# A change to a kernel

A Trainium2 kernel in raw Bass. Each change is traced through the code before it is run; then its result is given, and at the end why.

## The inputs

From the reference program:

~~~python
D_MODEL = 1024
BATCH = 1
SEQ = 512
DEPTH = 2
HEAD_DIM = 64
ROPE_THETA = 10000.0
EPS = 1e-6
NEG_INF = -1e30
Q_BLOCK = 128
MLA_HEADS = 8
MLA_Q_RANK = 256
MLA_KV_RANK = 128
MLA_NOPE_DIM = 64
MLA_ROPE_DIM = 32
MLA_V_DIM = 64
DIL_PATTERNS = ((128, 1), (512, 4), (2048, 16))
DIL_HEADS_PER_GROUP = 4
DIL_HEADS = DIL_HEADS_PER_GROUP * len(DIL_PATTERNS)
BAND_BLOCK = 128
NA_HEADS = 8
NA_KH = 8
NA_KW = 16
GRID_W = 64
N_BRANCH = 3
D_FF = -(-(8 * D_MODEL) // (3 * 256)) * 256
A_COLS = MLA_Q_RANK + MLA_KV_RANK + MLA_ROPE_DIM
B_COLS = 3 * DIL_HEADS * HEAD_DIM
C_COLS = 3 * NA_HEADS * HEAD_DIM
G_COLS = N_BRANCH * D_MODEL
IN_COLS = A_COLS + B_COLS + C_COLS + G_COLS
IN_SPLITS = (MLA_Q_RANK, MLA_Q_RANK + MLA_KV_RANK, A_COLS, A_COLS + B_COLS, A_COLS + B_COLS + C_COLS)
A_OUT = MLA_HEADS * MLA_V_DIM
B_OUT = DIL_HEADS_PER_GROUP * HEAD_DIM
C_OUT = NA_HEADS * HEAD_DIM
ATTN_W = D_MODEL // 2
N_Q_HEADS = ATTN_W // HEAD_DIM
N_KV_HEADS = N_Q_HEADS // 4
def setup_inputs(seed=0):
    out = dict(first_inputs(seed))
    for name, value in second_inputs(seed + 1).items():
        if name != "x":
            out[name + "_2"] = value
    return out
def setup_inputs(seed=0):
    import zlib
    import numpy as np
    out = dict(_drawn_inputs(seed))
    spreads = {}
    factors = {'g_mix': 8.0,
     'g_q': 8.0,
     'g_kv': 8.0,
     'rpb': 4.804,
     'g_ffn': 5.306,
     'g_final': 5.468,
     'b_ada_2': 8.0,
     'q_gain_2': 8.0,
     'k_gain_2': 8.0,
     'ln_b_2': 3.899}
    for name, (base, spread) in spreads.items():
        noise = np.random.default_rng([zlib.crc32(name.encode()), seed]).standard_normal(out[name].shape)
        drawn = base * np.exp(spread * noise) if base else spread * noise
        out[name] = __import__('jax').numpy.asarray(drawn.astype(out[name].dtype))
    for name, factor in factors.items():
        out[name] = (out[name] * factor).astype(out[name].dtype)
    return out
~~~

## The kernel

This version passes the check below. Parts that the changes do not touch are left out, as marked.

~~~python
from contextlib import ExitStack, contextmanager
import numpy as np
import concourse.bass as bass
from concourse import mybir
F32 = mybir.dt.float32
F32R = mybir.dt.float32r
ALU = mybir.AluOpType
ACT = mybir.ActivationFunctionType
AX_X = mybir.AxisListType.X
P = 128
T = 512
D = 1024
DC = D // P
DEPTH = 2
NQB = T // P
HALF_T = T // 2 + 2
HD = 64
EPS = 1e-6
LN_EPS = 1e-5
NEG = -1e30
THETA = 10000.0
# ... lines 22 to 25 left out
A_SCALE = (NOPE + ROPE) ** -0.5
# ... lines 27 to 56 left out
    def next(self, n=1):
        self.k += n
        return self.base + self.k
    def now(self):
        return self.base + self.k
# ... lines 62 to 64 left out
        before = [(c.base, c.k) for c, _ in counts]
# ... lines 66 to 72 left out
def build(nc, d):
    ctx = ExitStack()
    with ctx:
# ... lines 76 to 83 left out
        def own(name, shape, dt=F32):
            return at(name, shape, room(4 * int(np.prod(shape[1:]))), dt)
        TILE = 4 * T
# ... lines 87 to 97 left out
        s32 = at("s32", [P, DC, T], scr)
# ... lines 99 to 107 left out
        cvy = at("cvy", [P, T], scr + 10 * TILE)
# ... lines 109 to 121 left out
        lnsq = at("lnsq", [P, DC, T], hd)
# ... lines 123 to 135 left out
        prob = own("prob", [P, 2, 768])
        pt = own("pt", [P, 2, 768])
# ... lines 138 to 148 left out
        rope = own("rope", [P, 2, T])
# ... lines 150 to 155 left out
        k_rest = [at("k_rest0", [P, T], places[10], F32R), at("k_rest1", [P, T], tab_at, F32R)]
        cst = own("cst", [P, 2 * P + 4])
        ident, perm16 = cst[:, 0:P], cst[:, P:2 * P]
        ones, headsel = cst[:, 2 * P:2 * P + 1], cst[:, 2 * P + 2:2 * P + 4]
        v1_all = own("v1_all", [P, DEPTH + 1, N_V1])
        v1 = own("v1", [P, N_V1])
# ... lines 162 to 167 stand in the diff
        mod_all = own("mod_all", [P, DEPTH, ADA_UNITS])
        var = own("var", [P, 40])
        std = own("std", [P, 40])
        rs = own("rs", [P, 40])
        nt = own("nt", [P, 40])
        negmax = own("negmax", [P, 4])
        rhead = own("rhead", [P, 8])
        den = own("den", [P, 2, 8])
        rden = own("rden", [P, 8])
        one = own("one", [P, 1])
        inv = own("inv", [P, 2], F32R)
        inv_d, inv_p = inv[:, 0:1].bitcast(F32), inv[:, 1:2].bitcast(F32)
        dummy = own("dummy", [P, 32])
        rdens = own("rdens", [P, T])
        ring_g = [*ring_3, rdens[:]]
        out_b, out_c = rdens[:, B_HEADS * HD:], flat[:, 4 * C_WIN:]
        ps = [ctx.enter_context(nc.psum_tensor(f"ps{b}", [P, T], F32)) for b in range(8)]
        def sem(name):
            return ctx.enter_context(nc.semaphore(name))
# ... lines 187 to 192 left out
        bank_free = [sem(f"bank_free{b}") for b in range(2)]
# ... lines 194 to 199 left out
        sq_ready = sem("sq_ready")
        sum_ready = sem("sum_ready")
        mean_done = sem("mean_done")
        pair_ready = sem("pair_ready")
        nsum_done = sem("nsum_done")
        var_ready = sem("var_ready")
        std_ready = sem("std_ready")
# ... lines 207 to 212 stand in the diff
        gl_ready = sem("gl_ready")
        silu_ready = sem("silu_ready")
        ff_ready = sem("ff_ready")
        ln_ready = sem("ln_ready")
        post_done = sem("post_done")
# ... lines 218 to 270 left out
        in_v1, in_cst, in_tab, in_fmix = sem("in_v1"), sem("in_cst"), sem("in_tab"), sem("in_fmix")
# ... lines 272 to 274 left out
        dve_step = sem("dve_step")
# ... lines 276 to 286 left out
        VA_DVE = NQB - VA_ACT
        UNITS_1 = (73, 72)
        AT_C = 16
        sqa = [ada_acc[:, 0, 0:T], ada_acc[:, 0, T:2 * T], ada_acc[:, 1, 0:T]]
        N_TAB = 5
        WARM = 18
# ... lines 293 to 299 stand in the diff
            split_n = [Count(), Count()]
            ud_n, ada_n = [Count(1), Count(1)], [Count(), Count()]
            ln_n, kv_n, rope_n, pb_n = Count(), Count(), Count(), Count()
            def load(s, src, cols=UNIT, wait=True):
                if wait:
                    sp.wait_ge(split[s], split_n[s].next())
# ... lines 306 to 314 left out
            with repeat(sp, DEPTH, [(split_n[0], UNITS_1[0]), (split_n[1], UNITS_1[1]), (rope_n, 3),
# ... lines 316 to 363 left out
            sp.wait_ge(in_rope, 16 * (DEPTH + 1))
# ... lines 365 to 394 left out
        def _(pool):
            land_n, hi_n = [Count(), Count()], Count()
            done_n = [Count(), Count()]
            step_n, sq_n, ln_n, s_n, rhead_n = Count(), Count(), Count(), Count(), Count()
            pb_land_n, pb_done_n = Count(), Count()
            def cut(s, cols=UNIT):
                pool.wait_ge(landed[s], land_n[s].next(16))
                n = done_n[s].next()
                for first, free, made in ((0, half_used[s], half_split[s]), (HALF, unit_done[s], split[s])):
# ... lines 404 to 408 left out
                    pool.tensor_tensor(wlo[:, s, r], raw[:, s, r], whi[:, s, r].bitcast(F32),
                                       ALU.subtract).then_inc(made, 1)
            def cut_pb():
                pool.wait_ge(pb_landed, pb_land_n.next(16))
                pool.wait_ge(pb_done, pb_done_n.next())
                pool.tensor_tensor(whi_pb[:], raw_pb[:], one[:, 0:1].to_broadcast([P, 2 * P]), ALU.mult).then_inc(hi_made, 1)
                pool.wait_ge(hi_made, hi_n.next())
                pool.tensor_tensor(wlo_pb[:], raw_pb[:], whi_pb[:].bitcast(F32), ALU.subtract).then_inc(pb_split, 1)
            mk_n = Count()
            def ada(parts):
                for third, first, end in parts:
# ... lines 420 to 422 left out
                    for c in range(first, end):
# ... lines 424 to 428 left out
                        else:
                            pool.tensor_tensor(raw[:, s, :], raw[:, s, :], factor, ALU.mult).then_inc(ada_step, 1)
                            pool.wait_ge(ada_step, step_n.next())
                            pool.tensor_tensor(acc, acc, raw[:, s, :], ALU.add).then_inc(ada_used[s], 1)
            def pair_sums(src, ready, count):
                for c in range(0, DC - 2, 2):
                    pool.wait_ge(ready, count.next(2))
                    pool.tensor_tensor(lnsq[:, c], src[:, c], src[:, c + 1], ALU.add).then_inc(pair_ready, 1)
                count.next(2)
            def centre_far():
                pool.wait_ge(mean_kept, mk_n.next())
                for c in range(NEAR, DC):
                    pool.tensor_tensor(s32[:, c, :], x[:, c, :], cvu[:], ALU.subtract).then_inc(far_centred, 1)
# ... lines 442 to 446 left out
            with repeat(pool, DEPTH, [(land_n[0], (UNITS_1[0] + 12) * 16), (land_n[1], (UNITS_1[1] + 12) * 16),
# ... lines 448 to 456 left out
                pool.wait_ge(in_tab, 16 * N_TAB)
# ... lines 458 to 465 left out
                        for k in range(4):
                            cut(k % 2)
                        cut_pb()
                pairs(DC // 2)
                for part, n in enumerate(FF_PARTS):
# ... lines 471 to 483 stand in the diff
                    share = ring_g[i % len(ring_g)]
                    pool.wait_ge(rhead_ready, rhead_n.next())
                    pool.tensor_tensor(share, share, rhead[:, i % 8:i % 8 + 1].to_broadcast([P, T]),
                                       ALU.mult).then_inc(pn_ready, 1)
                cut(1)
                pairs(DC // 2 - 1)
                sq_n.next(DC)
            centre_far()
        @block.tensor
        def _(pe):
# ... lines 494 to 496 left out
            sum_n, rs_n, h_n, pair_n, gl_n = Count(), Count(), Count(), Count(), Count()
# ... lines 498 to 520 left out
            def unit(s, n, moving, rest, m=P, each=None, halfway=None, bank=None):
                if bank is None:
                    pe.wait_ge(bank_free[s], free_n[s].next())
# ... lines 524 to 553 left out
            def token_sums(chunks, bank=6, col=0, waits=None, first=True, last=True):
                for c, src in enumerate(chunks):
                    if waits:
                        pe.wait_ge(*waits[c])
                    for blk in range(NQB):
                        done = nc.tensor.matmul(ps[bank][:, col + blk:col + blk + 1], src[:, blk * P:(blk + 1) * P],
                                                ones, start=(first and c == 0 and blk == 0),
                                                stop=(last and c == len(chunks) - 1), skip_group_check=True)
                return done
            def spread(vals, col, bank):
                for blk in range(NQB):
                    last = nc.tensor.matmul(ps[bank][:, blk * P:(blk + 1) * P],
                                            vals[:, col + blk:col + blk + 1].to_broadcast([P, P]), ident,
                                            start=True, stop=True)
                return last
            def square_sums():
                pe.wait_ge(in_cst, 16)
                return token_sums([sq_sum[:]], waits=[(sum_ready, sum_n.next())])
            def spread_rs(bank=7):
                pe.wait_ge(rs_ready, rs_n.next())
                spread(rs, 0, bank).then_inc(rsb_done, 1)
# ... lines 575 to 667 left out
            with repeat(pe, DEPTH, [(split_n[0], UNITS_1[0]), (split_n[1], UNITS_1[1]), (free_n[0], 55), (free_n[1], 55),
# ... lines 669 to 673 left out
                h_hi, h_lo = h[:, 0:DC], h[:, DC:2 * DC]
# ... lines 675 to 677 left out
                square_sums().then_inc(nsum_done, 1)
# ... lines 679 to 686 left out
                def v_units(pairs_of_v, starts, banks, outputs=None, fill=lambda k: None, bank_read=lambda: None):
                    def turn_v(s):
                        pe.wait_ge(bank_free[s], free_v[s].next())
# ... lines 690 to 729 left out
                unit(0, DC, h_hi, h_lo, halfway=lambda: token_sums(sqa[2:3], bank=7).then_inc(nsum_done, 1))
                pe.wait_ge(fin_done, fin_n.now() + 2)
                pe.wait_ge(b_split, bs_n.next(2))
                pe.wait_ge(rs_ready, rs_n.next())
                spread(rs, AT_C, 6)
                spread(rs, AT_C + NQB, 7).then_inc(rsb_done, 1)
# ... lines 736 to 805 left out
                spread(rs, 0, 5).then_inc(rsb_done, 1)
# ... lines 807 to 821 left out
                pe.wait_ge(bank_free[1], free_n[1].now() + 1)
# ... lines 823 to 828 left out
                def c_scores(b, hh, bank):
                    if b == 0 and hh in (4, 6):
                        pe.wait_ge(bank_free[hh // 2 - 2], free_n[hh // 2 - 2].now() + 1)
# ... lines 832 to 848 left out
                with repeat(pe, DC // 2, [(split_n[0], 4), (split_n[1], 4), (gl_n, 6), (pr_n, 6), (pb_n, 2)]):
                    for e in range(2):
                        for k in range(4):
# ... lines 852 to 855 left out
                            if k < 3:
                                pe.wait_ge(gl_ready, gl_n.next())
                                tiles(k, s, DC, h_hi, h_lo).then_inc(unit_done[s], 1)
# ... lines 859 to 869 left out
                for part, n in enumerate(FF_PARTS):
                    if part == 0:
                        unit(0, DC, h_hi, h_lo, each=chunk_by_chunk(h_ready, h_n, DC), bank=2)
                        unit(1, DC, h_hi, h_lo, halfway=lambda: square_sums().then_inc(nsum_done, 1), bank=3)
# ... lines 874 to 881 left out
            sq_n = Count(SQ_1)
            def keep_clock(passes):
                for _ in range(passes):
                    nc.tensor.matmul(ps[2][:], inv[:, 0:1].to_broadcast([P, P]), y[:, 0, :], start=True, stop=True)
            def chunk_sums(src, ready, count):
                pair, done = pair_n.now(), count.now()
                pair_n.next(3)
                count.next(DC)
                return ([(lnsq[:, 2 * i], pair_ready, pair + i + 1) for i in range(3)]
                        + [(src[:, c], ready, done + c + 1) for c in (DC - 2, DC - 1)])
            def mean_of(parts, bank, column=inv_d, between=()):
                for i, (part, sm, count) in enumerate(parts):
                    if i < len(between):
                        keep_clock(between[i])
                    pe.wait_ge(sm, count)
                    last = nc.tensor.matmul(ps[bank][:], column.to_broadcast([P, P]), part, start=(i == 0),
                                            stop=(i == len(parts) - 1))
                last.then_inc(mean_done, 1)
            def norm_of_squares(between):
                parts = chunk_sums(lnsq, sq_ready, sq_n)
                for i, (part, sm, count) in enumerate(parts):
                    if i < len(between):
                        keep_clock(between[i])
                    sums = token_sums([part], bank=4, waits=[(sm, count)], first=(i == 0), last=(i == len(parts) - 1))
                sums.then_inc(nsum_done, 1)
                keep_clock(6)
                pe.wait_ge(rs_ready, rs_n.next())
                spread(rs, 0, 7).then_inc(rsb_done, 1)
            ln_n = Count()
# ... lines 911 to 927 stand in the diff
                keep_clock(6)
                h_n.next(DC)
                def head_sums(t):
                    pe.wait_ge(bank_free[t % 2], free_0[t % 2] + t // 2 + 1)
                    for blk in range(NQB):
                        last = nc.tensor.matmul(ps[6][:, 10 * blk + 2 * t:10 * blk + 2 * t + 2],
                                                sqt[:, t, blk * P:(blk + 1) * P], headsel, start=True, stop=True)
                    return last
                free_0 = [free_n[s].now() + 1 for s in range(2)]
                two_units(DC, h_hi, h_lo, chunk_by_chunk(h_ready, h_n, DC), (2, 3))
                for t in range(2, 6):
                    unit(t % 2, DC, h_hi, h_lo)
# ... lines 940 to 942 left out
                unit(0, DC, h_hi, h_lo)
                head_sums(4).then_inc(nsum_done, 1)
                pe.wait_ge(bank_free[1], free_0[1] + 3)
# ... lines 946 to 948 left out
                unit(1, DC, h_hi, h_lo)
                pairs(3, DC, h_hi, h_lo)
                pe.wait_ge(rs_ready, rs_n.next())
                def q_spread(t):
                    for blk in range(NQB):
                        for e in range(2):
                            col = 10 * blk + 2 * t + e
                            last = nc.tensor.matmul(ps[2 + t % 2][HD * e:HD * e + HD, blk * P:(blk + 1) * P],
                                                    rs[:, col:col + 1].to_broadcast([P, HD]), ident,
# ... lines 958 to 978 left out
                def channel_transforms():
                    pe.wait_ge(rope_in, 32)
                    for i in range(8):
                        t, blk = i // 4, i % 4
# ... lines 983 to 990 left out
                def gates_read():
                    pe.wait_ge(ch_used, chu_n.next(2))
                    for b in range(2):
                        pe.wait_ge(bank_free[b], free_n[b].now() + 1)
# ... lines 995 to 1026 left out
                token_sums([lnsq[:, 0]], bank=6, last=False)
                pe.wait_ge(bank_free[1], free_n[1].now() + 1)
                nc.tensor.matmul(ps[5][:], inv_d.to_broadcast([P, P]), x[:, DC - 1, :], start=False,
                                 stop=True).then_inc(mean_done, 1)
                token_sums([x[:, DC - 1, :]], bank=4, first=False)
                pe.wait_ge(sq_ready, sq_n.next(DC))
                token_sums([lnsq[:, DC - 1]], bank=6, first=False).then_inc(nsum_done, 1)
                nc.tensor.matmul(ps[3][:], inv_d.to_broadcast([P, P]), tmp[2], start=True, stop=False)
                nc.tensor.matmul(ps[3][:], inv_d.to_broadcast([P, P]), x[:, DC - 1, :], start=False,
                                 stop=True).then_inc(mean_twin, 1)
                keep_clock(2)
                pe.wait_ge(rs_ready, rs_n.next())
                spread(rs, 0, 7).then_inc(rsb_done, 1)
        @block.scalar
        def _(act):
            ud_n = [Count(1), Count(1)]
            free_n = [Count(1), Count(1)]
            var_n, hn_n, fin_n, post_n, gl_n, ff_n = Count(), Count(), Count(), Count(), Count(3), Count()
# ... lines 1045 to 1048 left out
            def copy_out(s, dst, src, scale=1.0, func=ACT.Copy, m=P):
                act.wait_ge(unit_done[s], ud_n[s].next())
                nc.scalar.activation(dst, src, func, scale=scale).then_inc(bank_free[s], 1)
            def root(cols, first=0):
                act.wait_ge(var_ready, var_n.next())
                nc.scalar.activation(std[:, first:first + cols], var[:, first:first + cols], ACT.Sqrt).then_inc(std_ready, 1)
            def lead_of(c, gain):
# ... lines 1056 to 1066 stand in the diff
                t_n.next(n)
                ahead = max(2, len(ring) - 1)
                chunks = cols // P
                def expo(i):
                    act.wait_ge(nm_ready, nm_n.next())
                    qb, hh = i // n_heads, i % n_heads
                    nc.scalar.activation(ring[i % len(ring)], src(i), ACT.Exp, bias=negmax[:, i % 4:i % 4 + 1],
                                         scale=1.0, accum_out=den[:, qb % 2, hh:hh + 1]).then_inc(p_ready, 1)
# ... lines 1075 to 1111 left out
            for t, name in ((tab_a, "tab_a"), (mask_b, "mask_b"), (cvec, "cvec"),
                            (gfin, "gfin"), (v2_all, "v2")):
                act.dma_start(t[:], d[name]).then_inc(in_tab, 16)
            with repeat(act, DEPTH, [(ud_n[0], UNITS_1[0]), (ud_n[1], UNITS_1[1]), (free_n[0], 55), (free_n[1], 55), (var_n, 3),
                                     (post_n, 10), (fin_n, 22), (proj_n, 8), (c_n, 3), (kv_n, KV_STEPS - 1), (nm_n, 80),
                                     (t_n, 80), (on_n, 12), (r_n, 12), (gl_n, 3 * DC), (m_n, DC), (ff_n, FF_TILES)]):
                def rope_tiles(scale, times):
                    with repeat(act, times, [(ud_n[0], 1), (ud_n[1], 1), (fin_n, 2)]):
                        for s in range(2):
                            act.wait_ge(fin_done, fin_n.next())
                            act.wait_ge(unit_done[s], ud_n[s].next())
                            for half in range(4):
                                to, frm = 32 * half, 32 * (half ^ 1)
                                last = nc.scalar.activation(ps[4 + s][to:to + 32, :], ps[s][frm:frm + 32, :], ACT.Copy,
                                                            scale=scale)
# ... lines 1127 to 1138 left out
                def latent(u):
                    act.wait_ge(unit_done[u % 2], ud_n[u % 2].next())
                    nc.scalar.activation(c3[:, u, :], ps[u % 2][:], ACT.Copy)
                    nc.scalar.activation(sqa[u], ps[u % 2][:], ACT.Square).then_inc(bank_free[u % 2], 1)
# ... lines 1143 to 1172 left out
                for i, bank in ((2, 3), (3, 4), (6, 7), (7, 1)):
                    act.wait_ge(proj_done, proj_n.now() + i + 1)
                    pair = i % 2 + i // 4 * 2
                    nc.scalar.activation(qa_[0:NOPE, 2 * pair, :], ps[bank][0:NOPE, :], ACT.Copy)
                    nc.scalar.activation(qa_[0:NOPE, 2 * pair + 1, :], ps[bank][NOPE:P, :], ACT.Copy).then_inc(nope_got, 1)
                proj_n.next(8)
                for pair in range(K_PAIRS):
# ... lines 1180 to 1182 left out
                    nc.scalar.activation(ka_[0:NOPE, 2 * pair + 1, :], ps[bank][NOPE:P, :], ACT.Copy,
                                         scale=A_SCALE).then_inc(kv_got, 1)
# ... lines 1185 to 1208 left out
                next_input(v1[:, DC:2 * DC])
                root(NQB)
                for part, n in enumerate(FF_PARTS):
                    with repeat(act, n, [(ud_n[0], 1), (ud_n[1], 1), (free_n[0], 1), (free_n[1], 1), (ff_n, 1)]) as j:
                        ud_n[0].next()
                        ud_n[1].next()
                        act.wait_ge(bank_free[0], free_n[0].next())
                        nc.scalar.activation(prob[:, 0, 0:T], tmp[1], ACT.Silu).then_inc(silu_ready, 1)
                        free_n[1].next()
                        act.wait_ge(ff_ready, ff_n.next())
                        nc.scalar.activation(y[:, bass.ds(j, 1), :].rearrange("p a t -> p (a t)"), tmp[0],
                                             ACT.Copy).then_inc(mhi_ready, 1)
                    for s in range(2):
# ... lines 1222 to 1235 stand in the diff
                    act.wait_ge(hn_ready, hn_n.next())
                    nc.scalar.activation(h[:, c, :], s32[:, c, :], ACT.Identity,
                                         bias=mod_all[:, lay, c:c + 1]).then_inc(hhi_ready, 1)
                for t, bank in enumerate((2, 3, 0, 1, 0)):
                    act.wait_ge(unit_done[t % 2], ud_n[t % 2].next())
                    nc.scalar.activation(qk2[:, t, :], ps[bank][:], ACT.Copy)
                    nc.scalar.activation(sqt[:, t, :], ps[bank][:], ACT.Square).then_inc(bank_free[t % 2], 1)
                copy_out(1, prob[:, 0, 0:T], ps[1][:])
                root(40)
# ... lines 1245 to 1264 left out
                def split_y2(t):
                    act.wait_ge(y2_ready, y2_n.next())
                    nc.scalar.activation(y[:, 4 + t, :], (cvy, ytmp, cvu, cvy)[t][:], ACT.Copy).then_inc(y2hi_ready, 1)
# ... lines 1268 to 1282 left out
                for m in range(DC):
                    act.wait_ge(bank_free[m % 2], free_n[m % 2].next())
                    if m == 0:
                        act.wait_ge(hn_ready, hn_n.next())
                    nc.scalar.activation(lnsq[:, m, :], x[:, m, :], ACT.Square).then_inc(sq_ready, 1)
# ... lines 1288 to 1290 left out
                for c in range(DC):
                    act.wait_ge(hn_ready, hn_n.next())
# ... lines 1293 to 1295 left out
        def _(dve):
# ... lines 1297 to 1299 left out
            nsum_n, std_n, rsb_n, hhi_n, rb_n = Count(), Count(), Count(), Count(), Count()
            post_n, proj_n, ch_n, fin_n = Count(10 * DEPTH), Count(), Count(), Count()
            s_n, t_n, o_n, p_n, r_n, yhi_n, bias_n = Count(), Count(), Count(), Count(), Count(), Count(), Count()
            adone_n, sq_n, pair_n, ln_n = Count(), Count(), Count(), Count()
# ... lines 1304 to 1307 left out
            def step(instruction):
                instruction.then_inc(dve_step, 1)
                dve.wait_ge(dve_step, st_n.next())
            def roots(cols, first=0, signal=True):
                r = slice(first, first + cols)
                dve.wait_ge(std_ready, std_n.next())
                step(nc.vector.reciprocal(rs[:, r], std[:, r]))
                step(nc.vector.tensor_tensor(nt[:, r], rs[:, r], rs[:, r], ALU.mult))
                step(nc.vector.scalar_tensor_tensor(out=nt[:, r], in0=nt[:, r], scalar=-0.5,
                                                    in1=var[:, r], op0=ALU.mult, op1=ALU.mult))
                last = nc.vector.scalar_tensor_tensor(out=rs[:, r], in0=nt[:, r], scalar=1.5, in1=rs[:, r],
                                                      op0=ALU.add, op1=ALU.mult)
                last.then_inc(rs_ready, 1) if signal else step(last)
# ... lines 1321 to 1323 left out
            def x_norm(cols):
                dve.wait_ge(nsum_done, nsum_n.next())
                variance(6, cols, 0, D, EPS).then_inc(var_ready, 1)
                roots(cols)
            def token_scale(bank):
                dve.wait_ge(rsb_done, rsb_n.next())
# ... lines 1330 to 1332 left out
            def rest(c, gain):
                dve.wait_ge(hhi_ready, hhi_n.next())
                nc.vector.scalar_tensor_tensor(out=h[:, DC + c, :], in0=x[:, c, :], scalar=gain[:, c:c + 1],
                                               in1=h[:, c, :].bitcast(F32), op0=ALU.mult, op1=ALU.subtract).then_inc(h_ready, 1)
            def square(c):
                dve.wait_ge(sq_ready, sq_n.next())
                if c > 0:
                    to = sq_sum[:] if c == DC - 1 else s32[:, 0, :]
                    added = nc.vector.tensor_tensor(to, s32[:, 0, :], s32[:, c, :], ALU.add)
                    added.then_inc(sum_ready, 1) if c == DC - 1 else step(added)
# ... lines 1343 to 1345 left out
            def add_x(first, m):
                chunk = x[:, bass.ds(m, 1), :].rearrange("p a t -> p (a t)")
                dve.wait_ge(unit_done[first], ud_n[first].next())
                nc.vector.tensor_tensor(chunk, ps[first][:], chunk, ALU.add).then_inc(bank_free[first], 1)
                free_n[first].next()
            def attention(n_heads, cols, maximum, move_pt, y_out, ring, slots, o_banks, out, r_bank, gated=False, between=None,
# ... lines 1352 to 1367 left out
                for i in range(n + 3):
# ... lines 1369 to 1406 left out
                    if i > 2 and (i - 2) % n_heads == 0:
# ... lines 1408 to 1410 left out
                        nc.vector.tensor_tensor(lo_, src, hi_.bitcast(F32), ALU.subtract).then_inc(y_ready, 1)
# ... lines 1412 to 1423 left out
            dve.wait_ge(sq_ready, sq_n.next(DC))
            nc.vector.tensor_reduce(sq_sum[:], s32[:].rearrange("p c t -> p t c"), AX_X, ALU.add).then_inc(sum_ready, 1)
            with repeat(dve, DEPTH, [(st_n, STEPS_1), (ud_n[0], UNITS_1[0]), (ud_n[1], UNITS_1[1]), (free_n[0], 55), (free_n[1], 55),
# ... lines 1427 to 1437 left out
                def b_rope(dst, first, times, scale=1.0):
                    with repeat(dve, times, [(free_n[0], 1), (free_n[1], 1), (swap_n[0], 1), (swap_n[1], 1),
                                             (turned_n, 2)]) as j:
                        for s in range(2):
                            dve.wait_ge(swapped[s], swap_n[s].next())
                            nc.vector.scalar_tensor_tensor(out=tmp[s], in0=ps[s][:], scalar=scale, in1=rope[:, 0, :],
                                                           op0=ALU.mult, op1=ALU.mult).then_inc(bank_free[s], 1)
                            nc.vector.tensor_tensor(ps[4 + s][:], ps[4 + s][:], rope[:, 1, :], ALU.mult).then_inc(half_turned, 1)
                            dve.wait_ge(bank_free[s], free_n[s].next())
                            dve.wait_ge(half_turned, turned_n.next())
                            to = dst[:, bass.ds(2 * j + (first + s), 1), :].rearrange("p a (f i) -> p (a i) f", f=4)
                            nc.vector.tensor_tensor(to, ps[4 + s][:].rearrange("p (i f) -> p i f", f=4),
                                                    tmp[s].rearrange("p (i f) -> p i f", f=4),
                                                    ALU.add).then_inc(fin_done, 1)
                def b_rest(src, lead, to):
                    dve.wait_ge(blead_ready, bl_n.next())
                    for hh in range(B_HEADS):
                        r = slice(HD * (hh % 2), HD * (hh % 2) + HD)
                        place, half = to(hh)
                        last = nc.vector.tensor_tensor(y[HD * half:HD * half + HD, place, :], src[r, hh // 2, :],
                                                       y[r, lead + hh, :].bitcast(F32), ALU.subtract)
# ... lines 1459 to 1465 left out
                for hh in range(B_HEADS):
                    zero = HD * (1 - hh % 2)
                    nc.vector.memset(y[zero:zero + HD, B_KREST[hh], :].bitcast(F32), 0.0)
                b_rest(kb_, B_K, lambda hh: (B_KREST[hh], hh % 2))
                b_rope(kb_, 4, 1)
# ... lines 1471 to 1476 stand in the diff
                                        ALU.mult).then_inc(bank_free[1], 1)
                free_n[1].next()
                def two(tile, first):
                    return tile[:, first:first + 2 * NQB].rearrange("p (a b) -> p a b", a=2)
                def for_both(tile):
                    return tile[:, 0:NQB].unsqueeze(1).to_broadcast([P, 2, NQB])
                dve.wait_ge(nsum_done, nsum_n.next())
                nc.vector.tensor_scalar(var[:, AT_C:AT_C + NQB], ps[6][:, 0:NQB], 1.0 / Q_RANK, None, ALU.mult)
                nc.vector.tensor_scalar(var[:, AT_C + NQB:AT_C + 2 * NQB], ps[7][:, 0:NQB], 1.0 / KV_RANK, None, ALU.mult)
                step(nc.vector.tensor_tensor(rs2[:], rs[:, 0:NQB], rs[:, 0:NQB], ALU.mult))
                step(nc.vector.tensor_tensor(two(var, AT_C), two(var, AT_C), for_both(rs2), ALU.mult))
                nc.vector.tensor_scalar(var[:, AT_C:AT_C + 2 * NQB], var[:, AT_C:AT_C + 2 * NQB], EPS, None,
                                        ALU.add).then_inc(var_ready, 1)
                roots(2 * NQB, AT_C, signal=False)
                nc.vector.tensor_tensor(two(rs, AT_C), two(rs, AT_C), for_both(rs), ALU.mult).then_inc(rs_ready, 1)
                dve.wait_ge(bank_free[1], free_n[1].now())
                step(nc.vector.tensor_tensor(krt[64:96, :], krt[64:96, :], prob_3[64:96, 0:T], ALU.add))
                nc.vector.scalar_tensor_tensor(out=krt[64:96, :], in0=krt[64:96, :], scalar=A_SCALE, in1=rsb[64:96, :],
                                               op0=ALU.mult, op1=ALU.mult)
                dve.wait_ge(rsb_done, rsb_n.next())
# ... lines 1497 to 1503 left out
                def v_scaled(times, order):
                    with repeat(dve, times, [(ud_n[0], 1), (ud_n[1], 1), (fin_n, 2)]):
                        for s in range(2):
# ... lines 1507 to 1510 left out
                            nc.vector.tensor_tensor(to, frm, by, ALU.mult).then_inc(bank_free[s], 1)
# ... lines 1512 to 1556 left out
                nc.vector.tensor_tensor(mod_all[:, bass.ds(lay, 1), :], ps[3][:, 0:ADA_UNITS].unsqueeze(1),
                                        v2_all[:, bass.ds(lay, 1), 0:ADA_UNITS], ALU.add).then_inc(mod_got, 1)
                dve.wait_ge(bias_in, bias_n.next(16))
                def c_queries(first):
                    for t in range(2):
# ... lines 1562 to 1564 left out
                        nc.vector.scalar_tensor_tensor(out=to, in0=frm, scalar=HD_SCALE, in1=by, op0=ALU.mult,
                                                       op1=ALU.mult).then_inc(bank_free[t], 1)
                def c_keys(first):
                    for t in range(2):
# ... lines 1569 to 1574 left out
                        last.then_inc(bank_free[t], 1)
# ... lines 1576 to 1588 left out
                with repeat(dve, DC // 2, [(ud_n[0], 4), (ud_n[1], 4), (sig_n, 6), (pr_n, 6), (mhi_n, 2), (st_n, 2), (pb_n, 2)]) as j:
                    for e in range(2):
# ... lines 1591 to 1604 left out
                        nc.vector.tensor_tensor(t1, t1, t2, ALU.add).then_inc(m_ready, 1)
                        dve.wait_ge(mhi_ready, mhi_n.next())
                        nc.vector.tensor_tensor(mg[:, bass.ds(2 * j + (DC + e), 1), :].rearrange("p a t -> p (a t)"), t1,
                                                mg[:, bass.ds(2 * j + e, 1), :].rearrange("p a t -> p (a t)").bitcast(F32),
                                                ALU.subtract).then_inc(mg_ready, 1)
# ... lines 1610 to 1626 left out
                def feed_forward(j, banks):
                    dve.wait_ge(unit_done[0], ud_n[0].next())
                    nc.vector.tensor_tensor(tmp[1], ps[banks[0]][:], rsb[:], ALU.mult).then_inc(bank_free[0], 1)
                    dve.wait_ge(unit_done[1], ud_n[1].next())
                    nc.vector.tensor_tensor(tmp[2], ps[banks[1]][:], rsb[:], ALU.mult).then_inc(bank_free[1], 1)
# ... lines 1632 to 1635 left out
                    dve.wait_ge(bank_free[1], free_n[1].next())
                    nc.vector.tensor_tensor(tmp[0], tmp[2], prob[:, 0, 0:T], ALU.mult).then_inc(ff_ready, 1)
                    dve.wait_ge(mhi_ready, mhi_n.next())
                    nc.vector.tensor_tensor(y[:, bass.ds(j + 8, 1), :].rearrange("p a t -> p (a t)"), tmp[0],
                                            y[:, bass.ds(j, 1), :].rearrange("p a t -> p (a t)").bitcast(F32),
                                            ALU.subtract).then_inc(mg_ready, 1)
                for part, n in enumerate(FF_PARTS):
# ... lines 1643 to 1649 left out
                        residual()
                    else:
                        residual_and_input(gnext[:])
            scales = mod_all[:, :, DC:3 * DC]
            nc.vector.tensor_scalar(scales, scales, 1.0, None, ALU.add).then_inc(mod_ready, 1)
            mean_n, far_n = Count(), Count()
# ... lines 1656 to 1684 stand in the diff
                dve.wait_ge(rsb_done, rsb_n.next())
                for c in range(DC + 2):
                    if c < DC:
                        nc.vector.scalar_tensor_tensor(out=s32[:, c, :], in0=s32[:, c, :], scalar=mod[:, DC + c:DC + c + 1],
                                                       in1=ps[7][:], op0=ALU.mult, op1=ALU.mult).then_inc(hn_ready, 1)
                    if c >= 2:
                        dve.wait_ge(hhi_ready, hhi_n.next())
                        nc.vector.scalar_tensor_tensor(out=h[:, DC + c - 2, :], in0=s32[:, c - 2, :],
                                                       scalar=mod[:, c - 2:c - 1], in1=h[:, c - 2, :].bitcast(F32),
                                                       op0=ALU.add, op1=ALU.subtract).then_inc(h_ready, 1)
                if lay == 0:
# ... lines 1696 to 1705 stand in the diff
                dve.wait_ge(post_done, post_n.next())
                nc.vector.tensor_copy(v2[:], ps[7][:].rearrange("p (c e) -> p c e", e=P)).then_inc(fin_done, 1)
                def q_rest(t):
                    dve.wait_ge(qhi_ready, qhi_n.next())
                    for g in range(2):
                        r, other = slice(HD * g, HD * g + HD), slice(HD * (1 - g), HD * (1 - g) + HD)
# ... lines 1712 to 1716 left out
                        last = nc.vector.tensor_tensor(lo_, qk2[r, t, :], hi_.bitcast(F32), ALU.subtract)
                    last.then_inc(q_split, 1)
                conv_out = (cvy[:], ytmp[:])
                def convolution(t):
                    w = [vec[:, 42 + 3 * t + j:43 + 3 * t + j] for j in range(3)]
                    out = conv_out[t]
                    step(nc.vector.tensor_tensor(cvu[:], aux[:, 4 + t, :], aux[:, 2 + t, :], ALU.mult))
                    step(nc.vector.tensor_scalar(out, cvu[:], w[1], None, ALU.mult))
                    step(nc.vector.scalar_tensor_tensor(out=out[:, 1:T], in0=cvu[:, 0:T - 1], scalar=w[0],
                                                        in1=out[:, 1:T], op0=ALU.mult, op1=ALU.add))
                    step(nc.vector.scalar_tensor_tensor(out=out[:, 0:T - 1], in0=cvu[:, 1:T], scalar=w[2],
                                                        in1=out[:, 0:T - 1], op0=ALU.mult, op1=ALU.add))
                    step(nc.vector.tensor_tensor(out, out, aux[:, 6 + t, :], ALU.mult))
                for t in range(6):
                    if t == 2:
                        for s in range(2):
                            dve.wait_ge(bank_free[s], free_n[s].now() + 7)
# ... lines 1734 to 1740 left out
                    if t >= 1:
# ... lines 1742 to 1745 left out
                        nc.vector.tensor_tensor(tile, tile, tmp[t % 2], ALU.add).then_inc(fin_done, 1)
# ... lines 1747 to 1749 left out
                def put_y(t, src):
                    dve.wait_ge(y2hi_ready, y2hi_n.next())
                    nc.vector.tensor_tensor(y[:, 12 + t, :], src, y[:, 4 + t, :].bitcast(F32),
                                            ALU.subtract).then_inc(y2_done, 1)
                for t in range(2):
                    dve.wait_ge(bank_free[t], free_n[t].now() + 10)
# ... lines 1756 to 1758 left out
                def channel_parts(head_factor):
                    for i in range(8):
                        t, blk = i // 4, i % 4
# ... lines 1762 to 1774 left out
                for t in range(2):
# ... lines 1776 to 1778 left out
                    nc.vector.tensor_tensor(fou[:, t, mid + 1:T], ps[2 + t][:, mid - 1:0:-1], odd[:, t, mid - 1:0:-1],
                                            ALU.subtract).then_inc(fou_ready, 1)
# ... lines 1781 to 1789 left out
                for m in range(DC):
# ... lines 1791 to 1797 left out
                    if m >= 2:
                        added = nc.vector.tensor_tensor(tmp[2], x[:, 0, :] if m == 2 else tmp[2], x[:, m - 1, :], ALU.add)
                        added.then_inc(sum_ready, 1) if m == DC - 1 else step(added)
                        dve.wait_ge(sq_ready, sq_0 + m)
                        added = nc.vector.tensor_tensor(lnsq[:, 0, :], lnsq[:, 0, :], lnsq[:, m - 1, :], ALU.add)
                        added.then_inc(sum_ready, 1) if m == DC - 1 else step(added)
# ... lines 1804 to 1806 left out
                    resid.then_inc(bank_free[m % 2], 1)
                    if m == 1:
                        step(nc.vector.tensor_tensor(x[:, 0, :], x[:, 0, :], ps[5][:], ALU.subtract))
                        nc.vector.memset(dummy[:, 13:14], 0.0).then_inc(hn_ready, 1)
# ... lines 1811 to 1814 left out
                dve.wait_ge(nsum_done, nsum_n.next())
# ... lines 1816 to 1818 left out
                nc.vector.tensor_tensor(var[:, first], var[:, first], nt[:, second], ALU.subtract).then_inc(var_ready, 1)
# ... lines 1820 to 1824 left out
                dve.wait_ge(rsb_done, rsb_n.next())
                for c in range(DC):
                    if c >= NEAR:
                        dve.wait_ge(far_centred, far_n.next())
                    nc.vector.scalar_tensor_tensor(out=s32[:, c, :], in0=s32[:, c, :], scalar=vec[:, 24 + c:25 + c],
                                                   in1=ps[7][:], op0=ALU.mult, op1=ALU.mult).then_inc(hn_ready, 1)
def tables():
    f = np.float32
    pos = np.arange(T, dtype=f)
    def angles(dim):
        inv = np.power(f(THETA), -np.arange(0, dim, 2, dtype=f) / f(dim)).astype(f)
# ... lines 1836 to 1843 left out
    inv = (f(1.0) / np.power(f(THETA), np.arange(0, half, 2, dtype=f) / f(half))).astype(f)
# ... lines 1845 to 1861 left out
        first = np.clip(qc - 8, 0, GRID - 16)
# ... lines 1863 to 1880 left out
def kernel(**inputs):
# ... lines 1882 to 1889 left out
    def blocks(first, n, width=P):
# ... lines 1891 to 1925 left out
    arrays = dict(
# ... lines 1927 to 1938 left out
        gfin=column(a["g_final"]), cvec=column(a["c_2"][0]),
# ... lines 1940 to 1949 left out
~~~

## The check

Each version is built for the chip and then run in the instruction-level simulator with its race detector on. The run must end, and the outputs must be finite and agree with the reference within bounds. A version can fail by a data race, a semaphore race, a deadlock, NaN or inf, wrong values, a read of memory that it has not written, or a refusal by the build. The simulator fills memory that was never written with NaN and refuses most reads of bytes that still belong to an earlier tile.

## Change 1, to the kernel above

~~~diff
--- before.py
+++ after.py
@@ -162,6 +162,7 @@
         gnext = own("gnext", [P, DC])
         rs2 = own("rs2", [P, NQB])
         gfin = own("gfin", [P, DC])
+        g_last = own("g_last", [P, 2])
         v2_all = own("v2_all", [P, DEPTH, N_V2])
         qg8 = own("qg8", [P, 1])
         cvec = own("cvec", [P, DC])
@@ -207,6 +208,8 @@
         rs_ready = sem("rs_ready")
         rsb_done = sem("rsb_done")
         hn_ready = sem("hn_ready")
+        usq_ready, fmean_kept = sem("usq_ready"), sem("fmean_kept")
+        USQ_0 = DC * (DEPTH - 1)
         hhi_ready = sem("hhi_ready")
         h_ready = sem("h_ready")
         rsb_ready = sem("rsb_ready")
@@ -293,7 +296,6 @@
         CH_BANKS = (5, 7, 6)
         SQ_1 = DC * (2 * DEPTH + 1)
         EARLY_ADA = 3
-        FIRST_ORDER = [1, 2, 3, 4, 5, 6, 7, 0]
         block = ctx.enter_context(nc.Block())
         @block.sync
         def _(sp):
@@ -471,13 +473,16 @@
                     pairs(n)
                     pairs(DC // 2, n * P)
             sq_n.next(SQ_1)
+            for c in range(0, DC - 2, 2):
+                pool.wait_ge(usq_ready, USQ_0 + c + 2)
+                pool.tensor_tensor(lnsq[:, c], lnsq[:, c], lnsq[:, c + 1], ALU.add).then_inc(pair_ready, 1)
             for lay in range(DEPTH):
                 cut(0)
                 cut(1)
                 if lay > 0:
                     centre_far()
                     pair_sums(x, ln_ready, ln_n)
-                pair_sums(lnsq, sq_ready, sq_n)
+                    pair_sums(lnsq, sq_ready, sq_n)
                 pairs(IN2_UNITS // 2 - 1)
                 cut(0)
                 for i in range(NQB * 8):
@@ -911,17 +916,32 @@
             for lay in range(DEPTH):
                 h_hi, h_lo = h[:, 0:DC], h[:, DC:2 * DC]
                 if lay == 0:
-                    for c in range(DC):
-                        if c == DC - 1:
-                            keep_clock(8)
+                    for c in range(DC - 2):
                         pe.wait_ge(h_ready, h_n.next())
                         nc.tensor.matmul(ps[5][:], inv[:, 0:1].to_broadcast([P, P]), h_hi[:, c, :], start=(c == 0), stop=False)
-                        last = nc.tensor.matmul(ps[5][:], inv[:, 0:1].to_broadcast([P, P]), h_lo[:, c, :], start=False,
-                                                stop=(c == DC - 1))
+                        nc.tensor.matmul(ps[5][:], inv[:, 0:1].to_broadcast([P, P]), h_lo[:, c, :], start=False, stop=False)
+                    h_n.next(2)
+                    for e in range(2):
+                        pe.wait_ge(bank_free[e], free_n[e].now() + 1)
+                        last = nc.tensor.matmul(ps[5][:], g_last[:, e:e + 1].to_broadcast([P, P]), x[:, DC - 2 + e, :],
+                                                start=False, stop=(e == 1))
                     last.then_inc(mean_done, 1)
+                    pair = pair_n.now()
+                    pair_n.next(3)
+                    token_sums([lnsq[:, 2 * i] for i in range(3)], bank=4, last=False,
+                               waits=[(pair_ready, pair + i + 1) for i in range(3)])
+                    token_sums([lnsq[:, c] for c in (DC - 2, DC - 1)], bank=4, first=False, last=False,
+                               waits=[(usq_ready, USQ_0 + c + 1) for c in (DC - 2, DC - 1)])
                     square_sums().then_inc(nsum_done, 1)
-                    norm_of_squares((10, 4, 6))
-                    spread(rs, NQB, 5).then_inc(rsb_done, 1)
+                    pe.wait_ge(fmean_kept, 1)
+                    for blk in range(NQB):
+                        last = nc.tensor.matmul(ps[4][:, NQB + blk:NQB + blk + 1], cvy[0:1, blk * P:(blk + 1) * P],
+                                                ones[0:1, :], start=False, stop=(blk == NQB - 1), skip_group_check=True)
+                    last.then_inc(nsum_done, 1)
+                    keep_clock(6)
+                    pe.wait_ge(rs_ready, rs_n.next())
+                    spread(rs, 0, 7).then_inc(rsb_done, 1)
+                    spread(rs, NQB, 4).then_inc(rsb_done, 1)
                 else:
                     mean_of(chunk_sums(x, ln_ready, ln_n), 3, between=(18, 2, 2))
                     norm_of_squares((16, 2, 2))
@@ -1056,11 +1076,14 @@
                 nc.scalar.activation(h[:, c, :], x[:, c, :], ACT.Copy, scale=gain[:, c:c + 1]).then_inc(hhi_ready, 1)
             def squared(c):
                 nc.scalar.activation(s32[:, c, :], x[:, c, :], ACT.Square).then_inc(sq_ready, 1)
-            def next_input(gain):
+            def next_input(gain, scaled_too=False):
                 for c in range(DC):
                     act.wait_ge(bank_free[c % 2], free_n[c % 2].next())
                     lead_of(c, gain)
                     squared(c)
+                    if scaled_too:
+                        nc.scalar.activation(lnsq[:, c, :], x[:, c, :], ACT.Square,
+                                             scale=gfin[:, c:c + 1]).then_inc(usq_ready, 1)
             def attention(n_heads, cols, src, move_pt, y_out, ring, slots, r_bank, gated=False, between=None, group=2):
                 n = NQB * n_heads
                 t_0 = t_n.now()
@@ -1222,14 +1245,15 @@
                         ud_n[s].next(DC // 2)
                         if part < 2:
                             free_n[s].next(DC // 2)
-                next_input(gnext[:])
+                act.wait_ge(in_tab, 16 * N_TAB)
+                next_input(gnext[:], scaled_too=True)
             for lay in range(DEPTH):
-                for k in range(DC):
-                    act.wait_ge(hn_ready, hn_n.next())
-                    c = FIRST_ORDER[k] if lay == 0 else k
-                    nc.scalar.activation(lnsq[:, k, :], s32[:, c, :], ACT.Square).then_inc(sq_ready, 1)
-                    if lay == 0 and k == 3:
-                        root(NQB, NQB)
+                if lay == 0:
+                    root(NQB, NQB)
+                else:
+                    for c in range(DC):
+                        act.wait_ge(hn_ready, hn_n.next())
+                        nc.scalar.activation(lnsq[:, c, :], s32[:, c, :], ACT.Square).then_inc(sq_ready, 1)
                 root(NQB)
                 act.wait_ge(mod_ready, 1)
                 for c in range(DC):
@@ -1471,6 +1495,7 @@
                 ud_n[0].next(8)
                 free_n[0].next()
                 dve.wait_ge(in_tab, 16 * N_TAB)
+                nc.vector.tensor_scalar(g_last[:], gfin[:, DC - 2:DC], 1.0 / D, None, ALU.mult)
                 dve.wait_ge(unit_done[1], ud_n[1].next(8))
                 nc.vector.tensor_tensor(krt[64:96, :], ps[1][0:32, :], tab_a[0:32, 0, :], ALU.mult)
                 nc.vector.tensor_tensor(prob_3[64:96, 0:T], ps[1][32:64, :], tab_a[32:64, 1, :],
@@ -1656,29 +1681,37 @@
             for lay in range(DEPTH):
                 vec, mod = v2_all[:, lay, :], mod_all[:, lay, :]
                 first, second = slice(0, NQB), slice(NQB, 2 * NQB)
-                def input_chunk(c):
-                    if lay == 0:
-                        return nc.vector.scalar_tensor_tensor(out=s32[:, c, :], in0=x[:, c, :], scalar=gfin[:, c:c + 1],
-                                                              in1=ps[5][:], op0=ALU.mult, op1=ALU.subtract)
-                    return nc.vector.tensor_tensor(s32[:, c, :], x[:, c, :], ps[3][:], ALU.subtract)
+                def final_centred(c):
+                    return nc.vector.scalar_tensor_tensor(out=s32[:, c, :], in0=x[:, c, :], scalar=gfin[:, c:c + 1],
+                                                          in1=ps[5][:], op0=ALU.mult, op1=ALU.subtract)
                 dve.wait_ge(mean_done, mean_n.next())
-                for k in range(DC):
-                    if lay == 0 and k == 3:
-                        dve.wait_ge(nsum_done, nsum_n.next())
-                        nc.vector.tensor_scalar(var[:, second], ps[6][:, first], 1.0 / D, EPS, ALU.mult,
-                                                ALU.add).then_inc(var_ready, 1)
-                    if lay == 0 and k == 5:
-                        roots(NQB, NQB, signal=False)
-                        step(nc.vector.tensor_tensor(rs2[:], rs[:, second], rs[:, second], ALU.mult))
-                    input_chunk(FIRST_ORDER[k] if lay == 0 else k).then_inc(hn_ready, 1)
-                dve.wait_ge(nsum_done, nsum_n.next())
                 if lay == 0:
-                    step(nc.vector.scalar_tensor_tensor(out=var[:, first], in0=ps[4][:, first], scalar=1.0 / D,
-                                                        in1=rs2[:], op0=ALU.mult, op1=ALU.mult))
+                    nc.vector.tensor_copy(cvy[0:1, :], ps[5][0:1, :]).then_inc(fmean_kept, 1)
+                    for c in range(1, 4):
+                        final_centred(c)
+                    dve.wait_ge(nsum_done, nsum_n.next())
+                    nc.vector.tensor_scalar(var[:, second], ps[6][:, first], 1.0 / D, EPS, ALU.mult,
+                                            ALU.add).then_inc(var_ready, 1)
+                    final_centred(4)
+                    roots(NQB, NQB, signal=False)
+                    step(nc.vector.tensor_tensor(rs2[:], rs[:, second], rs[:, second], ALU.mult))
+                    for c in range(5, 7):
+                        final_centred(c)
+                    dve.wait_ge(nsum_done, nsum_n.next())
+                    nc.vector.tensor_scalar(nt[:, first], ps[4][:, second], 1.0, None, ALU.mult)
+                    step(nc.vector.tensor_scalar(var[:, first], ps[4][:, first], 1.0 / D, None, ALU.mult))
+                    step(nc.vector.tensor_tensor(nt[:, first], nt[:, first], nt[:, first], ALU.mult))
+                    step(nc.vector.tensor_tensor(var[:, first], var[:, first], nt[:, first], ALU.subtract))
+                    step(nc.vector.tensor_tensor(var[:, first], var[:, first], rs2[:], ALU.mult))
                     nc.vector.tensor_scalar(var[:, first], var[:, first], LN_EPS, None, ALU.add).then_inc(var_ready, 1)
+                    final_centred(7)
                     roots(NQB, signal=False)
                     nc.vector.tensor_tensor(rs[:, first], rs[:, first], rs[:, second], ALU.mult).then_inc(rs_ready, 1)
+                    step(final_centred(0))
                 else:
+                    for c in range(DC):
+                        nc.vector.tensor_tensor(s32[:, c, :], x[:, c, :], ps[3][:], ALU.subtract).then_inc(hn_ready, 1)
+                    dve.wait_ge(nsum_done, nsum_n.next())
                     nc.vector.tensor_scalar(var[:, first], ps[4][:, first], 1.0 / D, LN_EPS, ALU.mult,
                                             ALU.add).then_inc(var_ready, 1)
                     roots(NQB)
@@ -1696,10 +1729,11 @@
                     dve.wait_ge(rsb_done, rsb_n.next())
                     for c in range(DC):
                         nc.vector.scalar_tensor_tensor(out=x[:, c, :], in0=x[:, c, :], scalar=gfin[:, c:c + 1],
-                                                       in1=ps[5][:], op0=ALU.mult, op1=ALU.mult)
+                                                       in1=ps[4][:], op0=ALU.mult, op1=ALU.mult)
                     dve.wait_ge(rope_in, 32)
                 step(nc.vector.tensor_scalar(qg8[:], vec[:, 40:41], HD_SCALE, None, ALU.mult))
-                sq_n.next(DC)
+                if lay > 0:
+                    sq_n.next(DC)
                 dve.wait_ge(nsum_done, nsum_n.next())
                 variance(6, 40, 0, HD, EPS).then_inc(var_ready, 1)
                 roots(40)
~~~

### Trace

**Step 1. Hunks in order.**
- `g_last` [P,2], 8 bytes per partition.
- New semaphores `usq_ready`, `fmean_kept`; `USQ_0 = 8*(2-1) = 8`. `FIRST_ORDER` removed.
- Pool: three in-place pair adds on `lnsq` before the second part's loop; the `sq_ready` pair sums only for `lay > 0`.
- PE, lay 0: mean into bank 5 from six h chunks and two x chunks; sums into bank 4, with the mean in columns 4..7; spreads to banks 7 and 4.
- ACT: `next_input` may also square `gfin*x` into `lnsq`; at lay 0 no squares of `s32`.
- DVE: writes `g_last`; lay 0 copies the mean to `cvy[0:1]`, computes the variance as a difference, and scales x from bank 4. `sq_n.next(DC)` only for `lay > 0`.

**Step 2. The formula.** Is the variance still the same quantity? Bank 5 holds m = mean(g·x). Bank 4 columns 0..3 hold sum((g·x)²), and columns 4..7 hold m. DVE forms (S/D − m²)·rs2 and adds `LN_EPS`. The removed code took sum((gx−m)²)/D·rs2, the same value. `s32 = gx − m` is then scaled by bank 7, holding `rs[first]*rs[second]`. `g_last = gfin[:,6:8]/D` matches chunks 6 and 7 (`DC - 2 + e`). The difference costs rounding only unless m² is close to S/D. The algebra agrees.

**Step 3. `usq_ready`.** `next_input(..., scaled_too=True)` runs once per layer inside `repeat(act, DEPTH)`: 8 after the first, 16 after the second. Pool waits for 10, 12, 14, so chunks (0,1), (2,3), (4,5) of the second pass. PE waits for 15 and 16 for chunks 6 and 7. ACT is strict FIFO and the only incrementer. The counts fit.

**Step 4. `sq_ready` and `pair_ready`.** Do the four counters stay equal after eight increments vanish? The first part ends at `SQ_1 = 8*5 = 40`. Lay 0 now gives only the m loop's 8, reaching 48. PE at lay 0 does only `sq_n.next(DC)`: 48. Pool does its closing `sq_n.next(DC)`: 48. DVE skips its `next(DC)`. At lay 1 pair sums start at 50 everywhere. `pair_ready` gains 3 at lay 0 as before, and PE takes `pair_n.next(3)`. Closed by the matching conditions.

**Step 5. `hn_ready`, `h_ready`, roots.** DVE drops eight `hn_ready` increments at lay 0 and ACT drops eight `hn_n.next()`; the next eight come from the `mod` scaling. PE waits for six h chunks and calls `h_n.next(2)`, so later counts hold. ACT's later writes of `h[:, c, :]` follow `hn_ready`, which follows `rsb_done` and all the mean matmuls. `var_ready` rises twice and ACT calls `root(NQB, NQB)` then `root(NQB)`; each `roots` waits for its own `std_ready`.

**Step 6. Waits for x chunks 6 and 7.** PE waits `bank_free[e] >= free_n[e].now() + 1`. Elsewhere that expression means that the last unit's bank was evacuated. The residual add is `add_x`, whose x write carries that increment: even chunks on bank 0, odd on bank 1. Chunk 6 is bank 0's last and chunk 7 is bank 1's, so both reads are ordered. This also orders `g_last`, written far earlier on DVE behind `in_tab`, with `step` waits since. ACT's own read of `gfin` is covered by `act.wait_ge(in_tab, 16 * N_TAB)`, five loads, 80.

**Step 7. Bank 4 bits.** `token_sums` starts only on chunk 0, block 0, clearing the whole bank's bits over all four quadrants. The Trainium skill's PSUM page says a matmul without the flag overwrites where the bit is clear, so columns 1..7 overwrite first, and columns 0..3 then accumulate. The mean matmuls use `start=False` on columns 4..7, whose bits are still clear. The stop flag is set only on column 7; the same page says `last_mm` has no effect, and `skip_group_check=True` is passed. The operands are `cvy[0:1, 128]`, stationary with K=1 and M=128, and `ones[0:1, :]`, moving with N=1, both fp32 at partition 0: legal. Output [128,1] gives m per token.

**Step 8. A circular wait?** PE issues the mean, bank 4 sums and `square_sums` (nsum 1), then waits for `fmean_kept`. DVE gives that directly after `mean_done`, before waiting for nsum 1. DVE reaches its second nsum wait after the `std_ready` of root one, which needs only nsum 1. PE's pair waits need Pool, which needs only `usq_ready`. Pool's following `cut(0)`, `cut(1)` come later than before, but PE needs those weights only after this. No cycle.

**Step 9. Spreads and readers of banks 4 and 5.** `spread(rs, NQB, 4)` follows `rs_ready`, which follows both DVE reads of bank 4. Bank 5 is no longer overwritten, which `step(final_centred(0))` needs as it runs after `rs_ready`. DVE waits for two `rsb_done`, for bank 7 and bank 4. Could a later PE write hit bank 4 while DVE scales x? The next printed units use banks 2, 3, 0, 1, with head sums in 6. The bank of `pairs(3, ...)` is not printed.

**Step 10. DVE hazards.** The Vector page warns that the drain does not make a read-after-write safe. `nt[:, first]` is written without a step, but the following `step(var...)` waits on a later instruction of the in-order engine before `nt` is squared. Every var update is stepped. `s32` chunks 1..7 precede later steps, and chunk 0 has its own. Each instruction has at most one PSUM tensor input. PE's read of `cvy` ends before nsum 2, ahead of later `cvy` writers on DVE.

**Step 11. `lnsq` during the residual.** The squares are now written while residual units still read `y`, and in both layers. Does `lnsq` share bytes with `y` or the weights? In the second part ACT writes `lnsq[:, m, :]` between output units, and `keep_clock` reads `y[:, 0, :]` while `lnsq` is live, so `y[:, 0]` at least is separate. `lnsq` sits at `hd`; the head buffers there, any constant kept there across layers and any DMA into it lie in left-out lines. DVE's next-layer `b_rope` writes wait for `swapped[s]`, which ACT presumably raises after its squares; the printed lines show no clash.

**Step 12. `cvy` at `scr + 10*TILE`.** `s32` covers tiles 0..7 of `scr`. Whether `sq_sum` overlaps tile 10 is left out; PE reads it about when `cvy` is written. No printed line shows an overlap.

**Step 13. Weighing.** Counts, bits, formula and order all close. The riskiest new access is the early `lnsq` write in each layer; the closest evidence for it is the second part's m loop writing `lnsq` beside running units. The remaining doubt is aliasing in left-out allocations. The forecast is a pass.

Verdict before the run: it passes the check (chance of passing: 77 in 100).

### Result

The version passed the check.

## Why change 1 passed

A near version failed with a data race:

~~~text
PsumBankConflict: PSUM bank conflict (core 0): PE WRITE(ps5) and the earlier DVE READ(ps5) both use PSUM bank 5, partitions 0-31, and nothing orders them: the earlier instruction is DVE instruction #1184 and engine PE is only synchronized with DVE instructions through #1183.
[cut]
~~~

From that version to this one:

~~~diff
--- before.py
+++ after.py
@@ -942,5 +942,5 @@
                     pe.wait_ge(rs_ready, rs_n.next())
                     spread(rs, 0, 7).then_inc(rsb_done, 1)
-                    spread(rs, NQB, 5).then_inc(rsb_done, 1)
+                    spread(rs, NQB, 4).then_inc(rsb_done, 1)
                 else:
                     mean_of(chunk_sums(x, ln_ready, ln_n), 3, between=(18, 2, 2))
@@ -1730,5 +1730,5 @@
                     for c in range(DC):
                         nc.vector.scalar_tensor_tensor(out=x[:, c, :], in0=x[:, c, :], scalar=gfin[:, c:c + 1],
-                                                       in1=ps[5][:], op0=ALU.mult, op1=ALU.mult)
+                                                       in1=ps[4][:], op0=ALU.mult, op1=ALU.mult)
                     dve.wait_ge(rope_in, 32)
                 step(nc.vector.tensor_scalar(qg8[:], vec[:, 40:41], HD_SCALE, None, ALU.mult))
~~~

The easiest place to break is the second spread after `pe.wait_ge(rs_ready, rs_n.next())`. On DVE, `rs_ready` is raised by `nc.vector.tensor_tensor(rs[:, first], rs[:, first], rs[:, second], ALU.mult).then_inc(rs_ready, 1)`. Only after that comes `step(final_centred(0))`, whose `in1=ps[5][:]` still reads bank 5. The PE wait therefore does not cover that read.

The near version ran `spread(rs, NQB, 5)` at this point. Its message reports a PE write of ps5 against DVE read #1184, with PE synchronized only through #1183. Likely #1183 is the `rs_ready` multiply and #1184 is `final_centred(0)`; the message gives no source lines.

This version writes `spread(rs, NQB, 4)`. The DVE reads of bank 4, `ps[4][:, second]` and `ps[4][:, first]`, both precede the `rs_ready` increment, so the wait covers them. The scaling of x reads `in1=ps[4][:]` behind its own `rsb_done` wait. Bank 5 keeps the mean for chunk 0.

The deciding rule comes from the message and agrees with the Trainium skill's PSUM page: two engines on one bank and quadrant need an order. The earlier kernel also spread to bank 5, but all its centring reads preceded `rs_ready`. That the near version would collide on a chip is not run.

The trace in hindsight. The forecast was right. Step 9 decided it: bank 4 is read before `rs_ready`, and bank 5 is left alone for `final_centred(0)`.

Step 4 is false in "pair sums start at 50 everywhere": only Pool waits for 50, 52 and 54; PE waits on `sq_ready` for 55 and 56. Step 10 is false in "Every var update is stepped": the two `var` writes carrying `var_ready` are not; the `std_ready` wait in `roots` covers them.

Step 6 relied on left-out residual calls. Step 11 used "presumably", and steps 9, 11 and 12 left doubts on later bank 4 use and on overlap of `lnsq` and `cvy`. The pass settles these for the simulator only.

To carry over. When a read of a PSUM bank is moved behind the semaphore increment that releases another engine, check each bank that engine writes after its wait: every earlier read of that bank must come before the increment, unless something else, such as a later wait ahead of the write, orders the write after the read.
